# A change to a kernel

A Trainium2 kernel in raw Bass. Each change is traced through the code before it is run; then its result is given, and at the end why.

## The inputs

From the reference program:

~~~python
D_MODEL = 1024
BATCH = 1
SEQ = 256
DEPTH = 1
D_MIX = D_MODEL
D_CONV = D_MIX // 2
D_RET = D_MIX - D_CONV
N_RET_HEADS = 4
RET_HEAD_DIM = D_RET // N_RET_HEADS
CONV_WIDTH = 31
CHUNK = 128
D_FF = ((8 * D_MODEL // 3 + 255) // 256) * 256
D_PLE = 256
ROPE_BASE = 10000.0
EPS = 1e-6
D_IN = 2 * D_CONV + 4 * D_RET
GRID_W = 64
MEM_LEN = 256
HG_HEADS = 8
HG_DIM = 128
HG_WIDTH = HG_HEADS * HG_DIM
HG_CHUNK = 64
NA_HEADS = 8
NA_DIM = 64
NA_WIDTH = NA_HEADS * NA_DIM
NA_KH = 8
NA_KW = 16
CA_HEADS = 4
CA_DIM = 128
CA_WIDTH = CA_HEADS * CA_DIM
N_BRANCH = 3
D_FF_2 = 2816
CONV_W = 3
F_FLOOR = 1e-12
MASK_NEG = -1e30
IN_SIZES = (HG_WIDTH,) * 5 + (NA_WIDTH,) * 3 + (CA_WIDTH,) + (D_MODEL,) * N_BRANCH
IN_COLS = sum(IN_SIZES)
_drawn_inputs = setup_inputs
def setup_inputs(seed=0):
    out = dict(first_inputs(seed))
    for name, value in second_inputs(seed + 1).items():
        if name != "x":
            out[name + "_2"] = value
    return out
def setup_inputs(seed=0):
    import zlib
    import numpy as np
    out = dict(_drawn_inputs(seed))
    spreads = {}
    factors = {'mix_pre_norm': 4.206,
     'conv_dw_b': 4.367,
     'conv_ln_w': 7.924,
     'conv_ln_b': 8.0,
     'mix_post_norm': 7.139,
     'ffn_pre_norm': 7.204,
     'ffn_post_norm': 8.0,
     'ple_post_norm': 27.666,
     'norm_mix_2': 8.0,
     'hg_gnorm_2': 8.0,
     'na_rpb_2': 33.574,
     'mem_norm_2': 21.428,
     'norm_ffn_2': 19.438,
     'conv_b_2': 39.753,
     'norm_final_2': 21.562}
    for name, (base, spread) in spreads.items():
        noise = np.random.default_rng([zlib.crc32(name.encode()), seed]).standard_normal(out[name].shape)
        drawn = base * np.exp(spread * noise) if base else spread * noise
        out[name] = __import__('jax').numpy.asarray(drawn.astype(out[name].dtype))
    for name, factor in factors.items():
        out[name] = (out[name] * factor).astype(out[name].dtype)
    return out
~~~

## The kernel

This version passes the check below. Parts that the changes do not touch are left out, as marked.

~~~python
from contextlib import ExitStack
import numpy as np
import concourse.bass as bass
from concourse import mybir
P = 128
D = 1024
S = 256
KT = D // P
DC = 512
DFF = 2816
FT = DFF // P
CW = 31
PACKED = (1, 2, 3)
# ... lines 14 to 18 left out
NA = 8
CA = 4
RET = 4
RAW = 3
UNITS = 4
UB = 8
SBUF_WORDS = 52912
ARENA_KIB = 84
PJ = 3
ALU = mybir.AluOpType
ACT = mybir.ActivationFunctionType
F32 = mybir.dt.float32
R32 = mybir.dt.float32r
# ... lines 32 to 40 stand in the diff
    ("ff", 0, 22, 16, "dve"), ("down", 0, 1, 8 * FT, "acc"), ("down_x", 0, 4, 0, "dve"),
    ("ple", 0, 1, 64, "acc"), ("memv", 0, 2, 16, "act"), ("ple_x", 0, 4, 0, "dve"),
    ("hq", 0, 4, 16, "act"), ("hff", 0, 4, 16, "act"), ("hfb", 0, 4, 16, "act"), ("hi", 0, 4, 16, "act"),
# ... lines 44 to 66 left out
        before = [m for m in RING if m < n and b in filled_banks(m) + read_banks(m)]
# ... lines 68 to 70 left out
NBLOCKS = FIRST_BLOCK[-1]
NSLOTS = NBLOCKS // 16
# ... lines 73 to 75 left out
def fill_step(n):
    return STEP[FIRST_BLOCK[n + 1]]
# ... lines 78 to 99 left out
SQ_BEFORE = {name: sum(c for _, c in STATS[:n]) for n, (name, _) in enumerate(STATS)}
VEC_SIZES = [("dw_w", 4 * CW), ("dw_b", 4), ("ln_w", 4), ("ln_b", 4), ("lb", 16), ("gnorm", 1),
             ("dw_p", len(PACKED) * 4 * PACKS), ("conv_w", 3 * 44), ("conv_b", 44)]
VEC = {}
# ... lines 104 to 118 stand in the diff
LEVELS = [1, 2, 4, 8, 16, 32, 64]
MASKED = 5
NCONST = NPARAM + MASKED * 32
def lo_count(u, who):
    return sum(1 for e in LO_ENGINE[:u + 1] if e == who)
def ahead_target(n):
    return min(NUNITS, FIRST_BLOCK[n] // UB + UNITS)
def split_target(n):
    return min(NUNITS, (FIRST_BLOCK[n + 1] - 1) // UB + UNITS)
def behind_target(n):
# ... lines 129 to 135 stand in the diff
            return ctx.enter_context(nc.sbuf_tensor(name, [P] + shape, F32))
        def sem(name):
            return ctx.enter_context(nc.semaphore(name))
# ... lines 139 to 141 left out
        def place(name, shape, dt=F32, offset=None):
            size = int(np.prod(shape)) * 4
            if offset is None:
                offset = top[0]
                top[0] += (size + 31) // 32 * 32
            assert offset + size <= base + 4 * SBUF_WORDS, (name, offset + size - base)
            return nc.alloc_sbuf_tensor_at(name, [P] + shape, dt, offset=offset)
        w_hi = place("w_hi", [UNITS, UB, P], R32)
        w_lo = place("w_lo", [UNITS, UB, P], R32)
# ... lines 151 to 154 left out
        raw = place("raw", [RAW, 16, P])
# ... lines 156 to 158 left out
        vec = place("vec", [NVEC])
        con = place("con", [NCONST])
        rstd = place("rstd", [2 * S])
        part = place("part", [len(HALVED), 4])
        std = place("std", [S])
        sums = place("sums", [3, len(TOKEN_NORMS)])
        eps = place("eps", [1])
        spare = place("spare", [16])
        gate_tmp = place("gate_tmp", [2, 2, S])
        prod_tmp = place("prod_tmp", [2, S])
        mem_k = place("mem_k", [CA, S])
# ... lines 170 to 179 stand in the diff
        k_raw = at(13, "k_raw", RET, S)
        v_ret = at(17, "v_ret", 2, DC)
        g_ret = at(21, "g_ret", RET, S)
# ... lines 183 to 187 left out
        rope = at(49, "rope", 2, S)
# ... lines 189 to 191 left out
        mem = at(25, "mem", 2, D)
# ... lines 193 to 197 left out
        gain = {name: at(kib, "gain_" + name, D)
# ... lines 199 to 226 left out
        y_tok = y[:].rearrange("p a s -> p (a s)").rearrange("p (t d) -> p t d", t=2)
        q_tok = sq[:].rearrange("p a s -> p (a s)").rearrange("p (t d) -> p t d", t=2)
        squares = gate_tmp[:].rearrange("p a b s -> p (a b s)")
        ring = ctx.enter_context(nc.psum_tensor("ring", [P, PJ + 1, 2, S], F32))
        pj = [ring[:, i] for i in range(PJ)]
        st = ring[:, PJ].rearrange("p a s -> p (a s)")
        acc = ctx.enter_context(nc.psum_tensor("acc", [P, 2, D], F32))
        acc4 = acc[:].rearrange("p t (b a s) -> p (t b) a s", b=2, a=2)
        sc = [acc[:, i // 2, 512 * (i % 2):512 * (i % 2) + 512] for i in range(4)]
        mix_keys = sem("mix_keys")
        load_x = [sem(f"load_x{i}") for i in range(2)]
        load_ident = sem("load_ident")
        load_params = sem("load_params")
        load_mem = sem("load_mem")
        load_gain = {name: sem("load_gain_" + name) for name in GAINS}
        load_side = sem("load_side")
        slot_ready = [sem(f"slot_ready{i}") for i in range(RAW)]
        hi_ready = sem("hi_ready")
        lo_ready = {"dve": sem("lo_ready_dve"), "pool": sem("lo_ready_pool")}
        pe_step = sem("pe_step")
# ... lines 247 to 259 left out
        dev_ready = sem("dev_ready")
        e_ready = sem("e_ready")
        t_full = sem("t_full")
        t_turned = sem("t_turned")
        t_hi = sem("t_hi")
# ... lines 265 to 270 left out
        freed = {"act": sem("freed_act"), "dve": sem("freed_dve")}
        gate_done = sem("gate_done")
# ... lines 273 to 277 left out
        x_ready = sem("x_ready")
        x_half = sem("x_half")
        acc_half = sem("acc_half")
# ... lines 281 to 287 stand in the diff
        conv_loaded = sem("conv_loaded")
        w_conv_ready = sem("w_conv_ready")
        packed_conv = sem("packed_conv")
# ... lines 291 to 338 left out
        def mat(name, i=0):
            c = CONST[name] + i * P
            return con[:, c:c + P]
        def fi(name, j=0):
            return INDEX[(name, j)]
        def bank(name, j):
            b = read_banks(fi(name, j))[0]
            return acc4[:, b - PJ - 1] if b > PJ else ring[:, b]
# ... lines 347 to 367 left out
        def gate_slot(name, j):
            return (freed_count(fi(name, j), "dve") - 1) % 2
        def wait_gate_slot(eng, name, j):
            d = freed_count(fi(name, j), "dve") - 1
            if d >= 2:
                eng.wait_ge(freed["dve"], d - 1)
        def wait_read(eng, name, j):
            n = fi(name, j)
            eng.wait_ge(freed[FILLS[n][3]], freed_count(n, FILLS[n][3]))
# ... lines 377 to 396 left out
        def as_f32(v):
            return v.bitcast(F32)
        def partners(first, b):
            n = first.shape[-1] * (first.shape[1] if len(first.shape) == 3 else 1)
            return bass.AP(tensor=first.tensor, offset=first.offset,
                           ap=[first.ap[0], [2 * b, n // (2 * b)], [HG * S + b, 2], [1, b]])
        block = ctx.enter_context(nc.Block())
        @block.sync
        def _(sp):
# ... lines 406 to 417 stand in the diff
                        if c:
                            sp.wait_ge(lo_ready[who], c)
                if n == FIRST_BLOCK[fi("mhg", 1)] // 16:
                    sp.wait_ge(toep_row, 16)
                    sp.wait_ge(level_ready, 1 + len(LEVELS))
                    for half in range(2):
                        for hd in range(NA):
                            off = (hd * 15 + 5 - half) * P
                            src = bass.AP(tensor=toep.tensor, offset=toep.offset + off, ap=[[1, 64], [P, 6], [1, 64]])
# ... lines 427 to 436 stand in the diff
                    sp.dma_start(rope[:], rope_tab).then_inc(load_side, 16)
                    sp.dma_start(decay[:], decay_tab).then_inc(load_side, 16)
# ... lines 439 to 445 stand in the diff
                if n == 9:
                    sp.wait_ge(conv_stored, 16)
                    for a in range(TAPS):
                        rows = bass.AP(tensor=uconv.tensor, offset=uconv.offset + a,
                                       ap=[[CW + 1 + S, 32], [32 * (CW + 1 + S), len(PACKED) * 4], [1, UW]])
                        sp.dma_start(u4[32 * a:32 * a + 32], rows).then_inc(conv_loaded, 16)
                if n == FIRST_BLOCK[fi("wout")] // 16 + 2:
                    sp.wait_ge(sc_done, SC_RO + RET)
                    sp.dma_start(p_in[:], pt).then_inc(load_ple, 16)
                    sp.dma_start(w_ple[:], wproj).then_inc(load_ple, 16)
                if n == FIRST_BLOCK[fi("wout")] // 16 + 3:
                    sp.wait_ge(packed_conv, len(PACKED))
# ... lines 458 to 470 left out
            for p in range(4):
                tt, half = divmod(p, 2)
# ... lines 473 to 477 left out
        def _(pool):
            chain = [0]
            def link(ins):
                chain[0] += 1
                ins.then_inc(pool_chain, 1)
                return chain[0]
            nc.gpsimd.memset(conv_in[:, :, 0:CW - 1], 0.0).then_inc(pad_ready, 1)
            nc.gpsimd.memset(conv_in[:, :, CW - 1 + S:], 0.0).then_inc(pad_ready, 1)
            nc.gpsimd.memset(prod_tmp[:, 0, 0:P], 0.0).then_inc(zero_ready, 1)
            pool.wait_ge(zero_ready, 1)
            pool.dma_start(toep, prod_tmp[0:NA * 15, 0, 0:P]).then_inc(toep_zero, 16)
            pool.wait_ge(toep_zero, 16)
            pool.dma_start(toep[:, 48:79], rpb).then_inc(toep_row, 16)
            fed = [0]
            def feed(target):
                for u in range(fed[0], target):
                    if LO_ENGINE[u] == "pool":
                        pool.wait_ge(hi_ready, u + 1)
# ... lines 496 to 501 stand in the diff
            pool.wait_ge(lb_exp, 1)
            for i in range(len(PACKED)):
                c = VEC["dw_p"] + i * 4 * PACKS
                taps = vec[:, c:c + 4 * PACKS].unsqueeze(2).to_broadcast([P, 4 * PACKS, 32])
# ... lines 506 to 509 left out
            for half in range(2):
                feed(ahead_target(fi("mhg", 1 + 2 * half)))
                pool.wait_ge(lo_ready["pool"], lo_count(fed[0] - 1, "pool"))
# ... lines 513 to 520 left out
                pool.wait_ge(toep_sel, half + 1)
            feed(NUNITS)
        @block.scalar
        def _(act):
            A = nc.scalar.activation
            chain = [0]
# ... lines 527 to 533 stand in the diff
                    nc.scalar.copy(w_hi[:, u % UNITS], unit_of_raw(u)).then_inc(hi_ready, 1)
                fed[0] = max(fed[0], target)
            def mean_square(name, tt, src, spare_out):
                n = NORM[name, tt]
                A(spare_out, src, ACT.Square, scale=1.0 / 32.0, accum_out=sums[:, 0, n:n + 1]).then_inc(mean_ready, 1)
            def deviation(name, tt):
                n = NORM[name, tt]
                act.wait_ge(mean_ready, n + 1)
                A(sums[:, 1, n:n + 1], sums[:, 0, n:n + 1], ACT.Sqrt, bias=eps[:, 0:1]).then_inc(dev_ready, 1)
            def sum_squares(stage, name, tt):
                wait_sum(act, stage, tt)
# ... lines 545 to 565 left out
            def turned_hi(stage, k):
                act.wait_ge(t_turned, 4 * TURNS.index(stage) + k + 1)
                nc.scalar.copy(turned_h(stage, k, 0), turned_bank(stage, k)).then_inc(t_hi, 1)
# ... lines 569 to 585 left out
            def wait_fill(name, j, behind=True):
                n = fi(name, j)
                side = n - fi("hi", 0)
                if LEVEL_AFTER.get(side, MASKED) < MASKED:
                    level_keys(LEVEL_AFTER[side])
                feed(split_target(n))
                act.wait_ge(pe_step, fill_step(n))
                if behind:
                    feed(behind_target(n))
            def copy_fill(name, j, dst, func=None, view=None):
                wait_fill(name, j)
                src = bank(name, j)[:]
                if func is None:
                    nc.scalar.copy(dst, src).then_inc(freed["act"], 1)
                else:
# ... lines 601 to 615 stand in the diff
                deviation("mem", tt)
# ... lines 617 to 643 stand in the diff
                A(conv_y[:, j], conv_y[:, j], ACT.Silu, bias=col("ln_b", j), scale=col("ln_w", j)).then_inc(mix_full, 1)
            act.wait_ge(s_ready, RET)
            for g in range(2):
# ... lines 647 to 653 stand in the diff
                A(sq[:, 4 + hd], sc[hd][:, 0:S], ACT.Square).then_inc(ret_squares, 1)
                nc.scalar.copy(o_ret[:, hd], sc[hd][:, 0:S]).then_inc(o_copied, 1)
            act.wait_ge(ret_stat, 1)
            A(rstd[:, 0:S], st[:, 0:S], ACT.Sqrt, bias=eps[:, 0:1]).then_inc(ret_root, 1)
            copy_fill("memk", 0, mem_k[:, 0:2])
            for g in range(2):
                act.wait_ge(ret_full, 2 * g + 2)
                nc.scalar.copy(mix[:, 0, 4 + 2 * g:6 + 2 * g], o_ret[:, 2 * g:2 * g + 2]).then_inc(mix_hi, 1)
            copy_fill("memk", 1, mem_k[:, 2:4])
            prime(ACT.Sqrt)
            def proj_out(k):
                act.wait_ge(proj_done, k + 1)
                nc.scalar.copy(ple_p[:, k // 2, 512 * (k % 2):512 * (k % 2) + 512], flat(bank("proj", k))
                               ).then_inc(freed["act"], 1)
# ... lines 668 to 748 left out
            def spread_far(i):
# ... lines 750 to 753 left out
                for n, bank_ in enumerate(banks):
                    for lo in range(0, P, b):
                        shift = b if lo % (2 * b) == 0 else -b
                        ins = nc.scalar.copy(near(lo, b, shift)[:, heads * n:heads * n + heads],
# ... lines 758 to 851 left out
            for j in range(24):
                if j < 22:
# ... lines 854 to 857 left out
                    for i in range(2):
                        ins = A(gate_tmp[:, j % 2, i], bank("up", j)[:, i], ACT.Identity,
# ... lines 860 to 874 left out
        def _(dve):
            V = nc.vector
            chain = [0]
            def link(ins):
                chain[0] += 1
                ins.then_inc(dve_chain, 1)
                return chain[0]
            def after(n):
                dve.wait_ge(dve_chain, n)
            def over(v, n):
                return v.unsqueeze(1).to_broadcast([P, n, S])
# ... lines 886 to 889 left out
            fed = [0]
            def feed(target):
                for u in range(fed[0], target):
                    if LO_ENGINE[u] == "dve":
                        dve.wait_ge(hi_ready, u + 1)
                        V.tensor_tensor(w_lo[:, u % UNITS], unit_of_raw(u), as_f32(w_hi[:, u % UNITS]),
                                        ALU.subtract).then_inc(lo_ready["dve"], 1)
                fed[0] = max(fed[0], target)
# ... lines 898 to 912 left out
            def sum_scaled(name, tt):
                dve.wait_ge(mean_ready, NORM[name, tt] + 1)
# ... lines 915 to 920 left out
            def x_normed(stage, name, tt, signal):
                dve.wait_ge(x_ready, 2 * SUMS.index(stage) + tt + 1)
                normed(x, name, tt, signal)
            def normed(src, name, tt, signal):
# ... lines 925 to 932 stand in the diff
                if half:
                    wait_sum(dve, stage, 1)
# ... lines 935 to 937 left out
                scale = 0.5 if stage == "wout2" else 1.0
                V.scalar_tensor_tensor(out=x[:, 1, c], in0=acc[:, 1, c], scalar=scale, in1=x[:, 1, c], op0=ALU.mult,
                                       op1=ALU.add).then_inc(x_ready if half else x_half, 1)
# ... lines 941 to 944 left out
            def turned_lo(stage, k):
                dve.wait_ge(t_hi, 4 * TURNS.index(stage) + k + 1)
                V.tensor_tensor(turned_h(stage, k, 1), turned_bank(stage, k), as_f32(turned_h(stage, k, 0)),
                                ALU.subtract).then_inc(freed["dve"], 1)
            def wait_gate(count):
                dve.wait_ge(gate_done, count)
# ... lines 951 to 964 stand in the diff
            seen, tap_of = [0] * 4, [CW if t in PACKED else 0 for t in range(4)]
            def tap(j):
                w = tap_of[j]
                tap_of[j] = w + 1
                src = conv_in[:, j, w:w + S]
# ... lines 970 to 974 left out
                ins = V.scalar_tensor_tensor(out=conv_y[:, j], in0=src, scalar=weight, in1=conv_y[:, j],
                                             op0=ALU.mult, op1=ALU.add)
                if min(tap_of) == CW:
                    ins.then_inc(conv_ready, 1)
                else:
                    seen[j] = link(ins)
            tiles_in = [0]
            def taps(count):
                for _ in range(count):
# ... lines 984 to 1002 stand in the diff
                wait_read(dve, "qk", 2 * i + 1)
                if i:
                    dve.wait_ge(rope_ready, 1)
                V.tensor_tensor(rope_a[:], t[:], over(rope[:, 0], 4), ALU.mult)
                for a, b in ((0, 64), (64, 0)):
                    sin = rope[b:b + 64, 1].unsqueeze(1).to_broadcast([64, 4, S])
                    n = link(V.tensor_tensor(rope_b[a:a + 64], t[b:b + 64], sin, ALU.mult))
                after(n)
                V.tensor_tensor(t[:], rope_a[:], rope_b[:], ALU.add).then_inc(rope_ready, 1)
            for j in range(4):
# ... lines 1013 to 1018 stand in the diff
            after(link(V.reciprocal(lb[:, 2], lb[:, 1])))
            after(link(V.tensor_tensor(lb[:, 3], lb[:, 1], lb[:, 2], ALU.mult)))
            after(link(V.tensor_tensor(lb[:, 4], lb[:, 3], lb[:, 3], ALU.subtract)))
            after(link(V.tensor_scalar(lb[:, 4], lb[:, 4], 0.0, 1.0, ALU.max, ALU.min)))
# ... lines 1023 to 1028 left out
            V.tensor_copy(rstd[:, S:2 * S], st[:, 0:S]).then_inc(stat_read, 1)
            dve.wait_ge(stat_read, STAT["ln_mean"] + 1)
            V.tensor_tensor(conv_y[:], conv_y[:], over(rstd[:, S:2 * S], 4), ALU.subtract).then_inc(conv_ready, 1)
# ... lines 1032 to 1037 stand in the diff
                dve.wait_ge(sc_done, SC_RET + hd + 1)
                V.tensor_tensor(s_ret[:, hd], sc[hd][:, 0:384], decay[:, hd], ALU.mult).then_inc(s_ready, 1)
            def ret_gate(g):
# ... lines 1041 to 1048 left out
                dve.wait_ge(mix_hi, p + 1)
                full = conv_y[:, 2 * p:2 * p + 2] if p < 2 else o_ret[:, 2 * p - 4:2 * p - 2]
                lo_part(mix, full, 2 * p, 2 * p + 2).then_inc(mix_ready, 1)
# ... lines 1052 to 1059 stand in the diff
            feed_behind("memk", 0)
            dve.wait_ge(ret_spread, 1)
            for hd in range(RET):
# ... lines 1063 to 1067 left out
            wait_gain("mix_post")
            wait_gain("ffn_pre")
# ... lines 1070 to 1126 left out
                return link(V.tensor_tensor(y_tok[:, tt], q_tok[:, tt], gain["ple_post"][:], ALU.mult))
# ... lines 1128 to 1312 left out
            half_eps("wout2")
# ... lines 1314 to 1319 left out
            for j in range(24):
                if j < 22:
# ... lines 1322 to 1330 left out
                    for i in range(2):
# ... lines 1332 to 1335 left out
                        ins = V.scalar_tensor_tensor(out=t[:, 0:S - 1], in0=b[:, i, 1:S], scalar=col("conv_w", 88 + ct),
# ... lines 1337 to 1357 left out
            scaled = link(V.tensor_tensor(y_tok[:, 1, near], x[:, 1, near], gain["final"][:, near], ALU.mult))
# ... lines 1359 to 1362 left out
            V.scalar_tensor_tensor(out=y_tok[:, 1, far], in0=x[:, 1, far], scalar=r, in1=gain["final"][:, far],
                                   op0=ALU.mult, op1=ALU.mult).then_inc(out_ready, 1)
        @block.tensor
        def _(pe):
            mm = nc.tensor.matmul
# ... lines 1368 to 1381 left out
            def open_fill(name, j):
                n = fi(name, j)
                for m in earlier_fills(n):
                    if name in WIDE and FILLS[m][0] == name:
                        wait_summed(pe, *FILLS[m][:2])
                    else:
                        pe.wait_ge(freed[FILLS[m][3]], freed_count(m, FILLS[m][3]))
                assert at_block[0] == FIRST_BLOCK[n] or FILLS[n][2] == 0
                return wide(name, j) if name in WIDE else bank(name, j)
            def tile_out(dst, src, kts=KT, ready=None, turn=0):
                for n in range(kts):
                    kt = (n + turn) % kts
                    w = take()
                    if ready is not None:
                        ready(n)
# ... lines 1397 to 1417 stand in the diff
            def wide_pair(name, j, ready):
                b = open_fill(name, j)
# ... lines 1420 to 1428 left out
            def pair(name, j, src, kts=KT, ready=None, turn=0):
                b = open_fill(name, j)
                tile_out(b[:, 0], src, kts, ready if j == 0 else None, turn)
                tile_out(b[:, 1], src, kts, None, turn)
# ... lines 1433 to 1445 left out
            def wait_turned(name, k):
                pe.wait_ge(freed["dve"], freed_count(fi(name + "_x", k), "dve"))
            def h_turned(name):
                def ready(kt):
                    if kt % 4 == 0:
                        wait_turned(name, 2 + kt // 4)
                return ready
            def turn(name, k, src):
                b = flat(open_fill(name + "_x", k))
                tt, q = divmod(k, 2)
                if name in NORMED:
                    pe.wait_ge(t_full, 4 * NORMED.index(name) + k + 1)
                else:
                    pe.wait_ge(x_ready, 2 * SUMS.index(name) + tt + 1)
                for c in range(4):
                    t = (4 * q + c) * P
                    last = nc.tensor.transpose(b[:, c * P:c * P + P], src[:, tt, t:t + P], mat("ident"))
                last.then_inc(t_turned, 1)
            def stream(name, src, kts, ready, head=0, tail=4, ahead_of=None):
                first = first_unit(name)
# ... lines 1466 to 1506 left out
                    pe.wait_ge(stat_read, STAT[name])
            def warm(n, where):
# ... lines 1509 to 1525 stand in the diff
            def conv_packed(i, t):
                for m in range(PACKS):
# ... lines 1528 to 1588 left out
            def proj(k):
                b = flat(open_fill("proj", k))
                tt, half = divmod(k, 2)
# ... lines 1592 to 1617 left out
            def ple_ready(i, tt):
                if i % 4 == 0:
                    wait_turned("down", 2 * tt + i // 4)
            stream("down", ff_part, FT, ff_kt(0, "ff"), ahead_of={FT - 4 + 7: ("down", (0, 1))})
            stream("ple", h_part, KT, ple_ready, head=4, tail=2, ahead_of={3: ("down", (2, 3))})
            def turns_of(tt):
                def turns():
                    turn("ple", 2 * tt, y_tok)
                    turn("ple", 2 * tt + 1, y_tok)
# ... lines 1627 to 1633 stand in the diff
            def tile(t, hd, tt):
                return t[:, hd, tt * P:tt * P + P]
            def diagonal():
# ... lines 1637 to 1808 left out
def host_layout(inputs):
# ... lines 1810 to 1817 left out
    def row_blocks(w, turn=0):
        k = w.shape[0] // P
        return [[w[kt * P:(kt + 1) * P, m * P:(m + 1) * P] for m in range(8)] for kt in [(n + turn) % k for n in range(k)]]
    def vecs(a, tiles):
# ... lines 1822 to 1835 left out
    gate, up = blocks(g["w_ffn_gate"][0], range(FT)), blocks(g["w_ffn_up"][0], range(FT))
# ... lines 1837 to 1854 left out
    wstream = np.empty((NSLOTS, P, 16, P), f)
# ... lines 1856 to 1860 left out
    vec = np.concatenate([
# ... lines 1862 to 1866 left out
    con = [np.eye(P, dtype=f)] + [np.full((P, P), 1.0 / n, f) for n in (512, 128)]
    con.append(np.tile(np.eye(32, dtype=f), (4, 1)))
    for b_ in LEVELS[:MASKED]:
        row, colm = idx[:, None] % 32, idx[None, :32]
        con.append(((row // (2 * b_) == colm // (2 * b_)) & (row // b_ != colm // b_)).astype(f))
    con = np.concatenate(con, axis=1)
    half = P // 2
# ... lines 1874 to 1876 left out
    rope = np.stack([np.concatenate([cos, cos]), np.concatenate([sin, -sin])], axis=1)
# ... lines 1878 to 1882 left out
        decay[:, hd, 0:S] = d
        decay[:, hd, S:] = d[:, 0:P]
    def act_t(a, tiles):
# ... lines 1886 to 1894 stand in the diff
        "wproj": np.ascontiguousarray(g["w_ple_proj"][0].reshape(2, P, D).transpose(1, 0, 2)),
        "vecs": np.ascontiguousarray(vec), "consts": np.ascontiguousarray(con, dtype=f),
        "rope_tab": np.ascontiguousarray(rope, dtype=f), "decay_tab": decay.astype(f),
        "rpb": np.ascontiguousarray(g["na_rpb_2"][0].reshape(NA * 15, 31)[:, ::-1]),
    }
def kernel(**inputs):
# ... lines 1901 to 1906 left out
    toep = nc.dram_tensor("toep", (NA * 15, P), F32, kind="Internal").ap()
    uconv = nc.dram_tensor("uconv", (len(PACKED) * P, CW + 1 + S), F32, kind="Internal").ap()
    program(nc, out=out, toep=toep, uconv=uconv, **args)
# ... lines 1910 to 1912 left out
~~~

## The check

Each version is built for the chip and then run in the instruction-level simulator with its race detector on. The run must end, and the outputs must be finite and agree with the reference within bounds. A version can fail by a data race, a semaphore race, a deadlock, NaN or inf, wrong values, a read of memory that it has not written, or a refusal by the build. The simulator fills memory that was never written with NaN and refuses most reads of bytes that still belong to an earlier tile.

## Change 1, to the kernel above

~~~diff
--- before.py
+++ after.py
@@ -32,9 +32,9 @@
 I32 = mybir.dt.int32
 AX = mybir.AxisListType
 STAGES = [
-    ("first_x", 0, 4, 0, "dve"), ("conv", 0, 4, 16, "dve"), ("qk", 0, 4, 16, "act"),
+    ("conv", 0, 4, 16, "dve"), ("qk", 0, 4, 16, "act"),
     ("v", 0, 1, 16, "act"), ("mem_x", 0, 1, 0, "dve"), ("v", 1, 1, 16, "act"), ("mem_x", 1, 1, 0, "dve"),
-    ("g", 0, 1, 16, "act"), ("mem_x", 2, 1, 0, "dve"), ("g", 1, 1, 16, "act"), ("mem_x", 3, 1, 0, "dve"),
+    ("g", 0, 1, 16, "dve"), ("mem_x", 2, 1, 0, "dve"), ("mem_x", 3, 1, 0, "dve"), ("g", 1, 1, 16, "dve"),
     ("memk", 0, 2, 16, "act"), ("wout", 0, 1, 64, "acc"),
     ("proj", 0, 1, 0, "act"), ("wout_x", 0, 2, 0, "dve"), ("proj", 1, 2, 0, "act"), ("wout_x", 2, 2, 0, "dve"),
     ("proj", 3, 1, 0, "act"),
@@ -104,15 +104,15 @@
 for _n, _c in VEC_SIZES:
     VEC[_n] = sum(c for n, c in VEC_SIZES[:len(VEC)])
 NVEC = sum(c for _, c in VEC_SIZES)
-GAINS = ("mix_pre", "mem", "mix_post", "ffn_pre", "ffn_post", "ple_post", "mix2", "ffn2", "final")
+GAINS = ("mem", "mix_post", "ffn_pre", "ffn_post", "ple_post", "mix2", "ffn2", "final")
 TOKEN_NORMS = [("mix_pre", 0), ("mix_pre", 1), ("mem", 0), ("mem", 1),
                ("mix_post", 0), ("ffn_pre", 0), ("mix_post", 1), ("ffn_pre", 1), ("ffn_post", 0), ("ffn_post", 1),
                ("ple_post", 0), ("ple_post", 1), ("mix2", 0), ("mix2", 1),
                ("ffn2", 0), ("ffn2", 1), ("final", 0), ("final", 1)]
 NORM = {key: n for n, key in enumerate(TOKEN_NORMS)}
 SUMS = ("wout", "down", "ple", "wout2", "down2")
-NORMED = ("first", "mem", "wout", "ple", "wout2")
-TURNS = ("first", "mem", "wout", "down", "ple", "wout2")
+NORMED = ("mem", "wout", "ple", "wout2")
+TURNS = ("mem", "wout", "down", "ple", "wout2")
 HALVED = ("wout2", "down2")
 CONST = {"ident": 0, "m512": P, "m128": 2 * P, "eye": 3 * P, "mask": 3 * P + 32}
 NPARAM = 3 * P + 32
@@ -129,7 +129,7 @@
     return min(NUNITS, FIRST_BLOCK[n + 1] // UB + UNITS)
 def freed_count(n, who):
     return sum(1 for f in FILLS[:n + 1] if f[3] == who)
-def program(nc, x_tok, mem_tok, pt, wstream, wproj, vecs, gains, consts, rope_tab, decay_tab, rpb, out, toep, uconv):
+def program(nc, x_tok, x_ch, pre, mem_tok, pt, wstream, wproj, vecs, gains, consts, rope_tab, decay_tab, rpb, out, toep, uconv):
     ctx = ExitStack()
     with ctx:
         def sb(name, shape):
@@ -170,10 +170,11 @@
         mem_v = place("mem_v", [2, DC])
         lb = place("lb", [6, 16])
         soft = place("soft", [2, 3, 2])
+        pre_col = place("pre_col", [KT])
+        r_row = place("r_row", [S])
         def at(kib, name, *shape, dt=F32):
             assert 1024 * kib + 4 * np.prod(shape) <= 1024 * ARENA_KIB, name
             return place(name, list(shape), dt, offset=arena + int(1024 * kib))
-        pre_row = at(41, "pre_row", D)
         conv_in = at(0, "conv_in", 4, CW + 1 + S)
         conv_y = at(5, "conv_y", 4, S)
         q_raw = at(9, "q_raw", RET, S)
@@ -281,7 +282,18 @@
         part_ready = sem("part_ready")
         part_eps = sem("part_eps")
         ones_ready = sem("ones_ready")
-        pre_spread = sem("pre_spread")
+        load_pre = sem("load_pre")
+        load_xt = [sem(f"load_xt{i}") for i in range(2)]
+        first_unit_ready = sem("first_unit_ready")
+        first_cast = sem("first_cast")
+        xt_hi_act = sem("xt_hi_act")
+        xt_hi_dve = sem("xt_hi_dve")
+        xt_lo = sem("xt_lo")
+        pre_inverse = sem("pre_inverse")
+        row_spread = sem("row_spread")
+        row_ready = sem("row_ready")
+        conv_gated = sem("conv_gated")
+        g_ready = sem("g_ready")
         pad_ready = sem("pad_ready")
         conv_ready = sem("conv_ready")
         conv_stored = sem("conv_stored")
@@ -406,12 +418,18 @@
             def load_row(name):
                 row = bass.AP(tensor=gains.tensor, offset=gains.offset + GAINS.index(name) * D, ap=[[0, P], [1, D]])
                 sp.dma_start(gain[name][:], row).then_inc(load_gain[name], 16)
-            row = bass.AP(tensor=gains.tensor, offset=gains.offset + GAINS.index("mix_pre") * D, ap=[[D, 1], [1, D]])
-            sp.dma_start(pre_row[0:1], row).then_inc(load_gain["mix_pre"], 16)
-            sp.dma_start(x[:, 0], x_tok[:, 0]).then_inc(load_x[0], 16)
+            sp.dma_start(y[:, 0:4], x_ch[:, 0:4]).then_inc(load_xt[0], 16)
+            sp.dma_start(pre_col[:], pre).then_inc(load_pre, 16)
+            sp.dma_start(raw[:, 0, 0:UB], wstream[0][:, 0:UB]).then_inc(first_unit_ready, 16)
+            sp.dma_start(y[:, 4:8], x_ch[:, 4:8]).then_inc(load_xt[1], 16)
+            sp.dma_start(raw[:, 0, UB:], wstream[0][:, UB:]).then_inc(slot_ready[0], 16)
+            sp.dma_start(raw[:, 1], wstream[1]).then_inc(slot_ready[1], 16)
+            for tt in range(2):
+                sp.dma_start(x[:, tt], x_tok[:, tt]).then_inc(load_x[tt], 16)
             sp.dma_start(con[:, 0:P], consts[:, 0:P]).then_inc(load_ident, 16)
-            sp.dma_start(x[:, 1], x_tok[:, 1]).then_inc(load_x[1], 16)
-            for n in range(NSLOTS):
+            sp.dma_start(vec[:], vecs).then_inc(load_params, 16)
+            sp.dma_start(con[:, P:NPARAM], consts[:, P:NPARAM]).then_inc(load_params, 16)
+            for n in range(2, NSLOTS):
                 if n >= RAW:
                     for who in ("dve", "pool"):
                         c = lo_count(2 * (n - RAW) + 1, who)
@@ -427,10 +445,7 @@
                             sp.dma_start(toep_t[64 * half:64 * half + 64, hd].rearrange("p (d c) -> p d c", c=64),
                                          src).then_inc(toep_load, 16)
                 sp.dma_start(raw[:, n % RAW], wstream[n]).then_inc(slot_ready[n % RAW], 16)
-                if n == 0:
-                    sp.dma_start(vec[:], vecs).then_inc(load_params, 16)
-                    sp.dma_start(con[:, P:NPARAM], consts[:, P:NPARAM]).then_inc(load_params, 16)
-                if n == 1:
+                if n == 2:
                     sp.dma_start(mem[:], mem_tok).then_inc(load_mem, 16)
                     load_row("mem")
                 if n == 6:
@@ -439,7 +454,7 @@
                     sp.dma_start(con[:, NPARAM:], consts[:, NPARAM:]).then_inc(load_side, 16)
                 if n == 8:
                     sp.wait_ge(pad_ready, 2)
-                    sp.wait_ge(freed["dve"], freed_count(fi("conv", 3), "dve"))
+                    sp.wait_ge(conv_gated, 4)
                     rows = bass.AP(tensor=uconv.tensor, offset=uconv.offset,
                                    ap=[[CW + 1 + S, P], [P * (CW + 1 + S), len(PACKED)], [1, CW + 1 + S]])
                     sp.dma_start(rows, conv_in[:, PACKED[0]:PACKED[0] + len(PACKED)]).then_inc(conv_stored, 16)
@@ -496,6 +511,7 @@
                         nc.gpsimd.tensor_tensor(w_lo[:, u % UNITS], unit_of_raw(u), as_f32(w_hi[:, u % UNITS]),
                                                 ALU.subtract).then_inc(lo_ready["pool"], 1)
                 fed[0] = max(fed[0], target)
+            pool.wait_ge(first_cast, 1)
             feed(1)
             pool.wait_ge(toep_row, 16)
             pool.wait_ge(load_params, 32)
@@ -527,7 +543,7 @@
             fed = [0]
             def feed(target):
                 for u in range(fed[0], target):
-                    if u % 2 == 0:
+                    if u in (1, 2) or u > 3 and u % 2 == 0:
                         act.wait_ge(slot_ready[(u // 2) % RAW], 16 * (u // 2 // RAW + 1))
                     if u >= UNITS:
                         act.wait_ge(pe_step, unit_step(u - UNITS))
@@ -601,15 +617,18 @@
                     A(dst, src, func).then_inc(freed["act"], 1)
             act.wait_ge(eps_ready, 2)
             prime(ACT.Sqrt)
+            act.wait_ge(load_pre, 16)
+            act.wait_ge(load_xt[0], 16)
+            for k in range(4):
+                A(h[:, 0, k], y[:, k], ACT.Identity, scale=pre_col[:, k:k + 1]).then_inc(xt_hi_act, 1)
+            act.wait_ge(first_unit_ready, 16)
+            nc.scalar.copy(w_hi[:, 0, 0:4], raw[:, 0, 0:4]).then_inc(hi_ready, 1)
+            fed[0] = 1
+            feed(ahead_target(0))
             for tt in range(2):
                 act.wait_ge(load_x[tt], 16)
                 mean_square("mix_pre", tt, x[:, tt], q_tok[:, tt])
                 deviation("mix_pre", tt)
-            turned_hi("first", 0)
-            feed(1)
-            for k in range(1, 4):
-                turned_hi("first", k)
-            feed(ahead_target(0))
             act.wait_ge(load_mem, 16)
             for tt in range(2):
                 mean_square("mem", tt, mem[:, tt], q_tok[:, tt])
@@ -617,27 +636,41 @@
             act.wait_ge(load_params, 32)
             for j in range(4):
                 wait_fill("conv", j)
-                wait_gate_slot(act, "conv", j)
-                A(gate_tmp[:, gate_slot("conv", j), 0], bank("conv", j)[:, 1], ACT.Sigmoid).then_inc(gate_done, 1)
+                wait_read(act, "conv", j)
+                gate = gate_tmp[:, gate_slot("conv", j), 1]
+                A(gate, gate, ACT.Sigmoid).then_inc(gate_done, 1)
             act.wait_ge(lb_exp, 1)
             A(lb[:, 1], lb[:, 0], ACT.Exp).then_inc(lb_exp, 1)
             for j in range(2):
                 copy_fill("qk", j, q_raw[:, 2 * j:2 * j + 2])
             for j in range(2):
                 copy_fill("qk", 2 + j, k_raw[:, 2 * j:2 * j + 2])
-            copy_fill("v", 0, v_ret[:, :, 0:256])
+            def v_out(j):
+                wait_fill("v", j)
+                act.wait_ge(pre_inverse, 2)
+                for tt in range(2):
+                    n = NORM["mix_pre", tt]
+                    ins = A(v_ret[:, tt, 256 * j:256 * j + 256], bank("v", j)[:, tt], ACT.Identity,
+                            scale=sums[:, 2, n:n + 1])
+                ins.then_inc(freed["act"], 1)
+            def g_out(j):
+                wait_fill("g", j)
+                wait_read(act, "g", j)
+                g = g_ret[:, 2 * j:2 * j + 2]
+                A(g, g, ACT.Silu).then_inc(g_ready, 1)
+            v_out(0)
             for i, t in enumerate(PACKED):
                 act.wait_ge(packed_conv, i + 1)
                 A(conv_y[:, t], sc[t][:, 0:S], ACT.Identity, bias=col("dw_b", t)).then_inc(packed_out, 1)
             prime(ACT.Sqrt)
             turned_hi("mem", 0)
-            copy_fill("v", 1, v_ret[:, :, 256:512])
+            v_out(1)
             turned_hi("mem", 1)
             act.wait_ge(conv_ready, 2)
             A(sq[:, 0:4], conv_y[:], ACT.Square).then_inc(sq_ready, 1)
             feed(split_target(fi("g", 0)))
             root("ln_var")
-            copy_fill("g", 0, g_ret[:, 0:2], ACT.Silu)
+            g_out(0)
             turned_hi("mem", 2)
             act.wait_ge(conv_ready, 3)
             for j in range(4):
@@ -647,7 +680,7 @@
                 act.wait_ge(mix_full, 2 * g + 2)
                 nc.scalar.copy(mix[:, 0, 2 * g:2 * g + 2], conv_y[:, 2 * g:2 * g + 2]).then_inc(mix_hi, 1)
             turned_hi("mem", 3)
-            copy_fill("g", 1, g_ret[:, 2:4], ACT.Silu)
+            g_out(1)
             prime(ACT.Sqrt)
             for hd in range(RET):
                 act.wait_ge(sc_done, SC_RO + hd + 1)
@@ -925,8 +958,7 @@
                 r = inverse(name, tt)
                 for half in range(2):
                     c = slice(512 * half, 512 * half + 512)
-                    g = acc[:, 0, c] if name == "mix_pre" else gain[name][:, c]
-                    V.scalar_tensor_tensor(out=y_tok[:, tt, c], in0=src[:, tt, c], scalar=r, in1=g,
+                    V.scalar_tensor_tensor(out=y_tok[:, tt, c], in0=src[:, tt, c], scalar=r, in1=gain[name][:, c],
                                            op0=ALU.mult, op1=ALU.mult).then_inc(signal, 1)
             def half_summed(stage, half):
                 h = HALVED.index(stage)
@@ -951,14 +983,27 @@
             gates = [0]
             V.memset(spare[:, 0:1], 1.0).then_inc(eps_ready, 1)
             V.memset(eps[:], EPS).then_inc(eps_ready, 1)
-            V.memset(rstd[0:1, 0:P], 1.0).then_inc(ones_ready, 1)
-            dve.wait_ge(pre_spread, 1)
+            V.memset(rstd[:, 0:P], 1.0).then_inc(ones_ready, 1)
+            def first_lo(k):
+                V.scalar_tensor_tensor(out=h[:, 1, k], in0=y[:, k], scalar=pre_col[:, k:k + 1],
+                                       in1=as_f32(h[:, 0, k]), op0=ALU.mult, op1=ALU.subtract).then_inc(xt_lo, 1)
+            dve.wait_ge(load_pre, 16)
+            for k in range(4):
+                dve.wait_ge(xt_hi_act, k + 1)
+                first_lo(k)
+            dve.wait_ge(first_unit_ready, 16)
+            V.tensor_copy(w_hi[:, 0, 4:8], raw[:, 0, 4:8]).then_inc(first_cast, 1)
+            dve.wait_ge(load_xt[1], 16)
+            for k in range(4, 8):
+                V.tensor_scalar(h[:, 0, k], y[:, k], pre_col[:, k:k + 1], None, ALU.mult).then_inc(xt_hi_dve, 1)
+            for k in range(4, 8):
+                dve.wait_ge(xt_hi_dve, k - 3)
+                first_lo(k)
+            feed(ahead_target(0))
             for tt in range(2):
-                dve.wait_ge(load_x[tt], 16)
-                normed(x, "mix_pre", tt, t_full)
-            for k in range(4):
-                turned_lo("first", k)
-            feed(ahead_target(0))
+                n = NORM["mix_pre", tt]
+                dve.wait_ge(dev_ready, n + 1)
+                V.reciprocal(sums[:, 2, n:n + 1], sums[:, 1, n:n + 1]).then_inc(pre_inverse, 1)
             dve.wait_ge(load_params, 32)
             logits = vec[:, VEC["lb"]:VEC["lb"] + 16]
             V.tensor_tensor(lb[:, 0], logits, logits, ALU.subtract).then_inc(lb_exp, 1)
@@ -984,19 +1029,25 @@
                     left = [j for j in range(4) if tap_of[j] < CW and j < tiles_in[0]]
                     if left:
                         tap(min(left, key=lambda j: (tap_of[j], j)))
+            dve.wait_ge(row_spread, 1)
+            V.tensor_copy(r_row[:], st[:, 0:S]).then_inc(row_ready, 1)
+            dve.wait_ge(row_ready, 1)
             dve.wait_ge(pad_ready, 1)
             for j in range(4):
                 gates[0] += 1
+                dve.wait_ge(pe_step, fill_step(fi("conv", j)))
+                gated = gate_tmp[:, gate_slot("conv", j)]
+                V.tensor_tensor(gated, bank("conv", j), over(r_row[:], 2), ALU.mult).then_inc(freed["dve"], 1)
                 feed_behind("conv", j)
                 wait_gate(gates[0])
-                V.tensor_tensor(conv_in[:, j, CW - 1:CW - 1 + S], bank("conv", j)[:, 0], gate_tmp[:, gate_slot("conv", j), 0],
-                                ALU.mult).then_inc(freed["dve"], 1)
+                V.tensor_tensor(conv_in[:, j, CW - 1:CW - 1 + S], gated[:, 0], gated[:, 1],
+                                ALU.mult).then_inc(conv_gated, 1)
                 if j == 1:
                     wait_gain("mem")
                     dve.wait_ge(load_mem, 16)
                     for tt in range(2):
                         normed(mem, "mem", tt, t_full)
-                wait_read(dve, "conv", j)
+                dve.wait_ge(conv_gated, j + 1)
                 tiles_in[0] = j + 1
                 taps(4)
             def rope_of(i, t):
@@ -1013,6 +1064,7 @@
                 feed_behind("qk", j)
                 taps(4)
             dve.wait_ge(load_side, 48)
+            after(link(V.tensor_tensor(rope[:], rope[:], over(r_row[:], 2), ALU.mult)))
             rope_of(0, q_raw)
             rope_of(1, k_raw)
             dve.wait_ge(lb_exp, 2)
@@ -1032,6 +1084,11 @@
             feed_fill("g", 0)
             root("ln_var", rstd[:, 0:S])
             V.tensor_tensor(conv_y[:], conv_y[:], over(rstd[:, 0:S], 4), ALU.mult).then_inc(conv_ready, 1)
+            def g_scaled(j):
+                dve.wait_ge(pe_step, fill_step(fi("g", j)))
+                V.tensor_tensor(g_ret[:, 2 * j:2 * j + 2], bank("g", j), over(r_row[:], 2), ALU.mult
+                                ).then_inc(freed["dve"], 1)
+            g_scaled(0)
             feed_behind("g", 0)
             turned_lo("mem", 2)
             for hd in range(RET):
@@ -1052,8 +1109,9 @@
             mix_lo(0)
             mix_lo(1)
             turned_lo("mem", 3)
+            g_scaled(1)
             feed_behind("g", 1)
-            wait_read(dve, "g", 1)
+            dve.wait_ge(g_ready, 2)
             gated = [ret_gate(g) for g in range(2)]
             dve.wait_ge(ret_root, 1)
             V.reciprocal(rstd[:, 0:S], rstd[:, 0:S]).then_inc(ret_inverse, 1)
@@ -1397,21 +1455,21 @@
                     for i, (a, b) in enumerate(PASSES):
                         last = mm(dst, w[a], src[:, b, kt], start=n == 0 and i == 0, stop=n == kts - 1 and i == 2)
                     step(last, at_block[0])
-            def first_pair(name, j, stage):
+            def first_pair(name, j, passes, wait_hi, wait_lo):
                 b = open_fill(name, j)
                 for i in range(2):
                     u = at_block[0] // UB
                     at_block[0] += UB
-                    for n, (w, part_of) in enumerate(((w_hi, 0), (w_lo, 0), (w_hi, 1))):
+                    for n, (w, part_of) in enumerate(passes):
                         if n == 0:
                             pe.wait_ge(hi_ready, u + 1)
-                        if n == 1:
+                        if w is w_lo:
                             pe.wait_ge(lo_ready[LO_ENGINE[u]], lo_count(u, LO_ENGINE[u]))
                         for kt in range(KT):
-                            if i == 0 and n == 0 and kt % 4 == 0:
-                                pe.wait_ge(t_hi, 4 * TURNS.index(stage) + 3 + kt // 4)
-                            if i == 0 and n == 2 and kt % 4 == 0:
-                                wait_turned(stage, 2 + kt // 4)
+                            if i == 0 and n == 0:
+                                wait_hi(kt)
+                            if i == 0 and part_of:
+                                wait_lo(kt)
                             last = mm(b[:, i], w[:, u % UNITS, kt], h[:, part_of, kt], start=n == 0 and kt == 0,
                                       stop=n == 2 and kt == KT - 1)
                     step(last, at_block[0])
@@ -1509,17 +1567,26 @@
                 for _ in range(4 * n):
                     mm(where, mat("ident"), mat("ident"), start=True, stop=True)
             pe.wait_ge(ones_ready, 1)
-            pe.wait_ge(load_gain["mix_pre"], 16)
-            for half in range(2):
-                last = mm(sc[half][:], rstd[0:1, 0:P], pre_row[0:1, 512 * half:512 * half + 512], start=True, stop=True)
-            last.then_inc(pre_spread, 1)
+            for _ in range(16):
+                mm(sc[2][:, 0:P], rstd[:, 0:P], rstd[:, 0:P], start=True, stop=True)
+            def first_hi(kt):
+                if kt < 4:
+                    pe.wait_ge(xt_hi_act, kt + 1)
+                else:
+                    pe.wait_ge(xt_hi_dve, kt - 3)
+                if kt == 4:
+                    pe.wait_ge(first_cast, 1)
+            first_pair("conv", 0, ((w_hi, 0), (w_hi, 1), (w_lo, 0)), first_hi, lambda kt: pe.wait_ge(xt_lo, kt + 1))
+            pair("conv", 1, h)
             pe.wait_ge(load_ident, 16)
-            warm(1, sc[2][:, 0:P])
-            for k in range(4):
-                turn("first", k, y_tok)
-            first_pair("conv", 0, "first")
             pe.wait_ge(load_params, 32)
-            for j in range(1, 4):
+            pe.wait_ge(pre_inverse, 2)
+            for tt in range(2):
+                n = NORM["mix_pre", tt]
+                last = mm(st[:, tt * P:tt * P + P], sums[:, 2, n:n + 1].to_broadcast([P, P]), mat("ident"),
+                          start=True, stop=True)
+            last.then_inc(row_spread, 1)
+            for j in range(2, 4):
                 pair("conv", j, h)
             for j in range(4):
                 pair("qk", j, h)
@@ -1627,7 +1694,10 @@
                 return turns
             token_pair("memv", 0, mem_n)
             token_pair("memv", 1, mem_n, between={(1, 5): turns_of(0), (1, 7): turns_of(1)})
-            first_pair("hq", 0, "ple")
+            def ple_hi(kt):
+                if kt % 4 == 0:
+                    pe.wait_ge(t_hi, 4 * TURNS.index("ple") + 3 + kt // 4)
+            first_pair("hq", 0, ((w_hi, 0), (w_lo, 0), (w_hi, 1)), ple_hi, h_turned("ple"))
             for stage in ("hq", "hff", "hfb"):
                 for j in range(stage == "hq", 4):
                     pair(stage, j, h)
@@ -1886,9 +1956,11 @@
         return np.ascontiguousarray(a.reshape(S, tiles, P).transpose(2, 1, 0))
     return {
         "x_tok": np.ascontiguousarray(g["x"].reshape(2, P, D).transpose(1, 0, 2)),
+        "x_ch": act_t(g["x"], KT),
+        "pre": np.ascontiguousarray(g["mix_pre_norm"].reshape(KT, P).T, dtype=f),
         "mem_tok": np.ascontiguousarray(g["mem_2"].reshape(2, P, D).transpose(1, 0, 2)),
         "gains": np.ascontiguousarray(np.stack([g[n].reshape(D) for n in (
-            "mix_pre_norm", "mem_norm_2", "mix_post_norm", "ffn_pre_norm", "ffn_post_norm", "ple_post_norm", "norm_mix_2", "norm_ffn_2",
+            "mem_norm_2", "mix_post_norm", "ffn_pre_norm", "ffn_post_norm", "ple_post_norm", "norm_mix_2", "norm_ffn_2",
             "norm_final_2")]), dtype=f),
         "pt": act_t(g["p"], 2),
         "wstream": wstream,
~~~

### Trace

1. The hunks, in order.
- STAGES: "first_x" goes. "g" is now freed by "dve". ("mem_x", 3) moves ahead of ("g", 1).
- GAINS, NORMED and TURNS lose the first norm. `program` gains `x_ch` and `pre`.
- SBUF: `pre_col` (32 bytes) and `r_row` (1 KiB) arrive, and `pre_row` goes. Thirteen semaphores arrive and two go.
- Sync queue: `x_ch` into `y`, slot 0 of `raw` in two halves, slot 1, then x and the parameters. The loop starts at n = 2, and the store waits on `conv_gated`.
- Pool: one wait on `first_cast`.
- ACT: makes h hi for k = 0..3 and half of unit 0. Sigmoid and Silu run in place, and `v_out` scales by token.
- DVE: the rest of h, half of unit 0, two reciprocals, `r_row`, scaled conv, rope and g.
- PE: `first_pair` takes passes, and a matmul pair spreads r into `st`.
- Host: adds `x_ch` and `pre`, and drops one gain row.

2. Start of the weight ring. ACT runs `nc.scalar.copy(w_hi[:, 0, 0:4], ...)` after `first_unit_ready`, giving `hi_ready` = 1. DVE writes w_hi[:, 0, 4:8] and gives `first_cast` = 1. Could PE read blocks 4..7 too early? `first_hi` at kt = 4 waits `first_cast`, before the first such read. For Pool, the wait on `first_cast` stands before `feed(1)`, so a subtraction of unit 0 there sees both halves. LO_ENGINE is left out, but `feed(1)` followed by Pool's parameter work fits unit 0 belonging to Pool.

3. ACT's raw waits. `fed[0] = 1` and ahead_target(0) = 4. Unit 1 waits slot_ready[0] >= 16, which the second half's DMA supplies. Unit 2 waits slot_ready[1] >= 16, and unit 3 shares that slot. Unit 4 waits slot 2 at 16, from n = 2. Unit 6 waits slot 0 at 32, from n = 3, and that DMA waits for the lo parts of units 0 and 1. The DVE cast of raw[:, 0, 4:8] precedes `first_cast`, hence also Pool's lo part of unit 0. The counts match the increments.

4. h and y. ACT waits `load_pre` and `load_xt[0]`, and gives `xt_hi_act` 1..4. DVE waits each before `first_lo(k)`. For k = 4..7 it waits `load_xt[1]`, writes hi, then waits `xt_hi_dve` k - 3 before reading it back. The Trainium skill's Vector page warns that a same-engine read after write is not safe by itself, and that wait covers the case. PE reads h[:, 1, kt] after `xt_lo` >= kt + 1. The passes hi*hi, hi*lo, lo*hi are the same three products in another order, with start at n = 0, kt = 0 and stop at n = 2, kt = 7. The memory norm overwrites `y_tok`, a view of y, only after conv 1; ACT's reads of y were awaited through `xt_hi_act`, and DVE's own reads are covered by its wait on `row_spread`, which PE gives after its waits on `xt_lo`. Closed.

5. Spreading r. ACT computes mean and root, and DVE waits `dev_ready` n + 1 and takes reciprocals, giving `pre_inverse` = 2. PE's stationary operand is sums[:, 2, n] broadcast to [P, P] and the moving one is the identity, so out[m, s] = r[s]. The tokens 0..127 and 128..255 land in columns of one bank. Does the second start harm the first? The Trainium skill's PSUM page says it clears bits and not data, and neither matmul accumulates afterwards. DVE reads after `row_spread`. A later statistic in `st` depends on `conv_ready`, which DVE gives after that copy.

6. A cycle at the start? DVE holds conv 0 until `row_spread`, which PE issues after conv 1. Conv 1 needs units 2 and 3, which ACT feeds without PE. Their lo parts come from DVE's earlier `feed(ahead_target(0))`, or from Pool, whose printed wait is `lb_exp`, raised by DVE before the `row_spread` wait. Conv 0 and 1 take different ring banks among three, so neither waits for a free. Conv 2 needs units 4 and 5: ACT feeds them inside `wait_fill("conv", 0)`, before `wait_read`. No cycle on the printed lines.

7. Conv gating. Conv j now has freed count j + 1, so the slots are 0, 1, 0, 1. DVE writes both halves of the slot and raises freed["dve"]. ACT waits that count and applies Sigmoid to half 1. DVE waits `gate_done` j + 1, multiplies into `conv_in` and raises `conv_gated`. Conv 2 rewrites slot 0 after DVE has waited conv_gated for conv 0, by when ACT is done. The PSUM bank has one reader, DVE, so the free before the gating is sound. The store of `conv_in` waits `conv_gated` 4, so the old freed count is rightly gone. The change to later DVE counts is -4 + 2 = -2, so the parity of later gate slots stays.

8. Freed order around g. The DVE counts are conv 1..4, mem_x0 5, mem_x1 6, g0 7, mem_x2 8, mem_x3 9, g1 10. DVE issues g_scaled(0), turned_lo 2, turned_lo 3, g_scaled(1), which agrees. The turned_lo calls 0 and 1 are in left-out lines.
ACT's g_out(0) waits 7. DVE reaches it after `root("ln_var")`, which ACT does before g_out(0). ACT's g_out(1) waits 10, after turned_hi 3 and both mix_hi, which DVE needs first. No cycle.

9. PE's own order of mem_x3 and g1 is left out. Does either order break? `open_fill` checks block position only for weighted fills, and mem_x3 has size 0, so g1's position is unmoved. On a plain three-bank rotation, g1 shares a bank with g0 and mem_x3 with mem_x1. Either order of issue waits for frees that do not need the other fill. A hang here is not shown.

10. Scaling algebra. Channel-major conv and g take r by column through `r_row`. Token-major v takes r by partition in ACT's scale. The rope table is multiplied by r before both rope_of calls, with `after(link(...))` before its reads, and q_raw and k_raw stay unscaled. Each consumer of h gets r once. ACT's Silu in place is awaited by `g_ready` 2 before ret_gate. ACT's freed count drops both g fills, as `g_out` no longer raises it.

11. Operands. `over(r_row[:], 2)` is [P, 2, S] and matches a bank, with only one input in PSUM. `pre` is [P, KT], and `x_ch` from act_t is [P, KT, S]. GAINS and the host's gain rows both lose their first entry. PE's warm matmuls write sc[2] from `rstd` after `ones_ready`; later rewrites of rstd follow conv fills. The space sum cannot be formed, and growth is about 1 KiB.

12. Weighing. No fault stands on the printed lines. The riskiest access is ACT's Sigmoid on a half of `gate_tmp` that DVE has just written; `wait_read(act, "conv", j)` closes one side and `wait_gate(gates[0])` the other. The unseen PE order near g1 and the ownership of unit 0 leave some doubt. The forecast is a pass.

Verdict before the run: it passes the check (chance of passing: 80 in 100).

### Result

The version passed the check. It also gave the right result on a Trainium2 chip.

## Why change 1 passed

A near version failed with a data race:

~~~text
RaceCondition: Single-core race (core 0)
READ(g_ret_77) without proper synchronization with prior op WRITE(g_ret_77) which is DVE instruction #120, but this READ is only synchronized with DVE instructions through #119.
Prior Instruction I-2648 : DVE TensorTensor wait:S[pe_step]>=24 out=[dt.float32@g_ret_77_set+512:[[1024, 128], [1, 512]]] in=[dt.float32@ring_set+1024:[[2048, 128], [1, 512]], dt.float32@r_row_71_set:[[256, 128], [0, 2], [1, 256]]] op=AluOpType.mult  update:S[freed_dve]++1
[cut]
~~~

From that version to this one:

~~~diff
--- before.py
+++ after.py
@@ -35,5 +35,5 @@
     ("conv", 0, 4, 16, "dve"), ("qk", 0, 4, 16, "act"),
     ("v", 0, 1, 16, "act"), ("mem_x", 0, 1, 0, "dve"), ("v", 1, 1, 16, "act"), ("mem_x", 1, 1, 0, "dve"),
-    ("g", 0, 1, 16, "dve"), ("mem_x", 2, 1, 0, "dve"), ("g", 1, 1, 16, "dve"), ("mem_x", 3, 1, 0, "dve"),
+    ("g", 0, 1, 16, "dve"), ("mem_x", 2, 1, 0, "dve"), ("mem_x", 3, 1, 0, "dve"), ("g", 1, 1, 16, "dve"),
     ("memk", 0, 2, 16, "act"), ("wout", 0, 1, 64, "acc"),
     ("proj", 0, 1, 0, "act"), ("wout_x", 0, 2, 0, "dve"), ("proj", 1, 2, 0, "act"), ("wout_x", 2, 2, 0, "dve"),
~~~

`freed["dve"]` is one counter for every DVE-freed fill, and `wait_read(act, "g", 1)` takes its target from the STAGES order through `freed_count`. The wait is right only if DVE raises the counter in that same order. DVE runs `turned_lo("mem", 3)` and then `g_scaled(1)`.

With ("mem_x", 3) listed before ("g", 1), the counts are conv 1 to 4, mem_x 0 and 1 at 5 and 6, g 0 at 7, mem_x 2 and 3 at 8 and 9, g 1 at 10. ACT therefore waits 10, the increment of the multiply that writes `g_ret[:, 2:4]`.

The near version listed g 1 before mem_x 3, so its target was 9, which `turned_lo("mem", 3)` already supplies. The message agrees: the prior op is a DVE TensorTensor writing g_ret at +512 (head 2) with `freed_dve` ++1, and the reader was ordered only through #119, one short of #120. It reads ring at +1024, bank 2, where a three-bank rotation puts g 1 in the near order. The reader's line is cut; likely it is ACT's Silu in `g_out(1)`. The rule comes from the code's counting and the message. The conv gates use the same counter, with fills and increments both in order j.

The trace in hindsight. The forecast was right, and step 8 decided it: it counted g 1 at 10 and matched that to DVE's order, mem_x 3 before g 1. Step 9 asked whether the order matters only as a hang on PE's side, while the swapped list shifts ACT's wait to 9.

Step 6 is false in "whose printed wait is `lb_exp`": Pool's printed waits there also include `first_cast`, `toep_row` and `load_params`; the no-cycle finding stands.

Steps 3, 6 and 9 leaned on left-out lines (LO_ENGINE, the bank map, PE's order). The pass settles, for this version, the doubts on PE's order and on unit 0's owner.

To carry over. When a fill is moved to a shared completion counter whose wait targets come from a stage list, check that the list's order of that engine's fills equals the order in which the engine issues its increments, here mem_x 3 against g 1.
